# A change to a kernel

A Trainium2 kernel in Tile for eight cores. Each change is traced through the code before it is run; then its result is given, and at the end why.

## The reference

~~~python
import math
import jax, jax.numpy as jnp
from jax import lax
import numpy as np
D_MODEL = 1024
BATCH = 1
SEQ = 512
DEPTH = 1
CHUNK = 64
N_META = 16
QBLK = 128
SB_HEADS = 8
SB_HEAD_DIM = D_MODEL // SB_HEADS
DF_HEADS = 8
DF_HEAD_DIM = D_MODEL // (2 * DF_HEADS)
SB_W = SB_HEADS * SB_HEAD_DIM
DF_QK_W = DF_HEADS * 2 * DF_HEAD_DIM
DF_V_W = DF_HEADS * 2 * DF_HEAD_DIM
IN_W = 3 * SB_W + 2 * DF_QK_W + DF_V_W
D_FF = -(-(8 * D_MODEL) // (3 * 256)) * 256
EPS = 1e-6
kernel_name = 'hybrid_stickbreak_diffattn_block'
def rmsnorm(x, g):
    xf = x.astype(jnp.float32)
    y = xf * lax.rsqrt(jnp.mean(xf * xf, axis=-1, keepdims=True) + EPS)
    return (y * g.astype(jnp.float32)).astype(x.dtype)
def stick_breaking_block(q, k, v, qpos, kpos):
    z = jnp.einsum('bhqd,bhkd->bhqk', q, k).astype(jnp.float32) * (SB_HEAD_DIM ** -0.5)
    causal = kpos[None, :] < qpos[:, None]
    u = jnp.where(causal, jax.nn.log_sigmoid(-z), 0.0)
    rest = lax.cumsum(u, axis=3, reverse=True) - u
    log_a = jax.nn.log_sigmoid(z) + rest
    a = jnp.where(causal, jnp.exp(log_a), 0.0)
    return jnp.einsum('bhqk,bhkd->bhqd', a.astype(v.dtype), v)
def diff_attn_block(q, k, v, lam, slopes, qpos, kpos, qcid, kcid):
    s = jnp.einsum('bhcqd,bhckd->bhcqk', q, k).astype(jnp.float32) * (DF_HEAD_DIM ** -0.5)
    dist = jnp.abs(qpos[:, None] - kpos[None, :]).astype(jnp.float32)
    bias = -slopes[:, None, None] * dist
    mask = kcid[None, :] <= qcid[:, None]
    s = jnp.where(mask, s + bias[None, :, None], -jnp.inf)
    p = jax.nn.softmax(s, axis=-1)
    w = p[:, :, 0] - lam * p[:, :, 1]
    return jnp.einsum('bhqk,bhkd->bhqd', w.astype(v.dtype), v)
def setup_float32(seed: int = 0) -> dict:
    key = jax.random.key(0)
    ks = jax.random.split(key, 20)
    f32 = jnp.float32
    nrm = lambda k, shape, scale: (jax.random.normal(k, shape, f32) * scale)
    gain = lambda k, shape: 1.0 + 0.05 * jax.random.normal(k, shape, f32)
    return {
        'x': jax.random.normal(ks[0], (BATCH, SEQ, D_MODEL), f32),
        'meta': nrm(ks[1], (N_META, D_MODEL), 1.0),
        'norm_mix_g': gain(ks[2], (DEPTH, D_MODEL)),
        'w_in': nrm(ks[3], (DEPTH, D_MODEL, IN_W), D_MODEL ** -0.5),
        'w_gate': nrm(ks[4], (DEPTH, D_MODEL, 2 * D_MODEL), D_MODEL ** -0.5),
        'b_gate': nrm(ks[5], (DEPTH, 2 * D_MODEL), 0.1),
        'lam_q1': nrm(ks[6], (DEPTH, DF_HEAD_DIM), 0.1),
        'lam_k1': nrm(ks[7], (DEPTH, DF_HEAD_DIM), 0.1),
        'lam_q2': nrm(ks[8], (DEPTH, DF_HEAD_DIM), 0.1),
        'lam_k2': nrm(ks[9], (DEPTH, DF_HEAD_DIM), 0.1),
        'subln_g': gain(ks[10], (DEPTH, 2 * DF_HEAD_DIM)),
        'w_br_sb': nrm(ks[11], (DEPTH, SB_W, D_MODEL), SB_W ** -0.5),
        'w_br_df': nrm(ks[12], (DEPTH, DF_V_W, D_MODEL), DF_V_W ** -0.5),
        'w_out': nrm(ks[13], (DEPTH, D_MODEL, D_MODEL), D_MODEL ** -0.5),
        'norm_ffn_g': gain(ks[14], (DEPTH, D_MODEL)),
        'w_ffn_gate': nrm(ks[15], (DEPTH, D_MODEL, D_FF), D_MODEL ** -0.5),
        'w_ffn_up': nrm(ks[16], (DEPTH, D_MODEL, D_FF), D_MODEL ** -0.5),
        'w_ffn_down': nrm(ks[17], (DEPTH, D_FF, D_MODEL), D_FF ** -0.5),
        'norm_final_g': gain(ks[18], (D_MODEL,)),
    }
def reference_float32(x, meta, norm_mix_g, w_in, w_gate, b_gate, lam_q1, lam_k1, lam_q2, lam_k2,
              subln_g, w_br_sb, w_br_df, w_out, norm_ffn_g, w_ffn_gate, w_ffn_up,
              w_ffn_down, norm_final_g):
    B, S, D = x.shape
    L = N_META + S
    L_pad = -(-L // QBLK) * QBLK
    h = jnp.concatenate([
        jnp.broadcast_to(meta[None].astype(x.dtype), (B, N_META, D)),
        x,
        jnp.zeros((B, L_pad - L, D), x.dtype)], axis=1)
    pos = jnp.arange(L_pad)
    cid = jnp.where(pos < N_META, 0, (pos - N_META) // CHUNK + 1)
    slopes = jnp.exp2(-8.0 * (jnp.arange(DF_HEADS) + 1) / DF_HEADS).astype(jnp.float32)
    splits = [SB_W, 2 * SB_W, 3 * SB_W, 3 * SB_W + DF_QK_W, 3 * SB_W + 2 * DF_QK_W]
    for l in range(DEPTH):
        lam_init = 0.8 - 0.6 * math.exp(-0.3 * l)
        xn = rmsnorm(h, norm_mix_g[l])
        proj = xn @ w_in[l]
        sb_q, sb_k, sb_v, df_q, df_k, df_v = jnp.split(proj, splits, axis=-1)
        to_heads = lambda t, nh, dh: t.reshape(B, L_pad, nh, dh).transpose(0, 2, 1, 3)
        sq = to_heads(sb_q, SB_HEADS, SB_HEAD_DIM)
        sk = to_heads(sb_k, SB_HEADS, SB_HEAD_DIM)
        sv = to_heads(sb_v, SB_HEADS, SB_HEAD_DIM)
        dq = df_q.reshape(B, L_pad, DF_HEADS, 2, DF_HEAD_DIM).transpose(0, 2, 3, 1, 4)
        dk = df_k.reshape(B, L_pad, DF_HEADS, 2, DF_HEAD_DIM).transpose(0, 2, 3, 1, 4)
        dv = to_heads(df_v, DF_HEADS, 2 * DF_HEAD_DIM)
        lam = (jnp.exp(jnp.sum(lam_q1[l].astype(jnp.float32) * lam_k1[l].astype(jnp.float32)))
               - jnp.exp(jnp.sum(lam_q2[l].astype(jnp.float32) * lam_k2[l].astype(jnp.float32)))
               + lam_init)
        sb_blocks = []
        df_blocks = []
        for i in range(L_pad // QBLK):
            q0 = i * QBLK
            qe = q0 + QBLK
            lk = min(qe + CHUNK, L_pad)
            sb_blocks.append(stick_breaking_block(
                sq[:, :, q0:qe], sk[:, :, :qe], sv[:, :, :qe], pos[q0:qe], pos[:qe]))
            df_blocks.append(diff_attn_block(
                dq[:, :, :, q0:qe], dk[:, :, :, :lk], dv[:, :, :lk], lam, slopes,
                pos[q0:qe], pos[:lk], cid[q0:qe], cid[:lk]))
        o_sb = jnp.concatenate(sb_blocks, axis=2).transpose(0, 2, 1, 3).reshape(B, L_pad, SB_W)
        o_df = jnp.concatenate(df_blocks, axis=2)
        o_df = (rmsnorm(o_df, subln_g[l]) * (1.0 - lam_init)).transpose(0, 2, 1, 3).reshape(B, L_pad, DF_V_W)
        y_sb = o_sb @ w_br_sb[l]
        y_df = o_df @ w_br_df[l]
        gates = jax.nn.sigmoid(xn @ w_gate[l] + b_gate[l]).reshape(B, L_pad, 2, D)
        merged = gates[:, :, 0] * y_sb + gates[:, :, 1] * y_df
        h = h + merged @ w_out[l]
        hn = rmsnorm(h, norm_ffn_g[l])
        h = h + (jax.nn.silu(hn @ w_ffn_gate[l]) * (hn @ w_ffn_up[l])) @ w_ffn_down[l]
    y = rmsnorm(h, norm_final_g)
    return y[:, N_META:N_META + S]
_drawn_inputs = setup_float32
def setup_float32(seed=0):
    import zlib
    import numpy as np
    out = dict(_drawn_inputs(seed))
    spreads = {}
    factors = {'lam_q1': 172.336, 'lam_k2': 200.0, 'lam_k1': 8.0}
    for name, (base, spread) in spreads.items():
        noise = np.random.default_rng([zlib.crc32(name.encode()), seed]).standard_normal(out[name].shape)
        drawn = base * np.exp(spread * noise) if base else spread * noise
        out[name] = __import__('jax').numpy.asarray(drawn.astype(out[name].dtype))
    for name, factor in factors.items():
        out[name] = (out[name] * factor).astype(out[name].dtype)
    return out
def setup_inputs():
    return {k: jnp.asarray(v).astype(jnp.bfloat16) for k, v in setup_float32(0).items()}
def reference(**inputs):
    out = reference_float32(**{k: v.astype(jnp.float32) for k, v in inputs.items()})
    return jax.tree.map(lambda v: v.astype(jnp.bfloat16), out)
~~~

## The kernel

This version passes the check below. Lines that stand in the diff are not repeated here, as marked.

~~~python
# ... lines 1 to 3 stand in the diff
BF = mybir.dt.bfloat16
F32 = mybir.dt.float32
AF = mybir.ActivationFunctionType
ALU = mybir.AluOpType
AX = mybir.AxisListType
ENG = mybir.EngineType
ALL = ("core_a", "core_b", "hbm")
NEG = -1.0e30
EPS = 1e-6
LNEXP = "natural_log_exp_and_others"
def input_shard_spec():
    return {
        "w_gate": (None, None, ALL),
        "b_gate": (None, ALL),
        "w_ffn_gate": (None, None, ALL),
        "w_ffn_up": (None, None, ALL),
        "w_ffn_down": (None, ALL, None),
    }
def kernel(tc, ins, outs):
    nc = tc.nc
    V, S, G, T, Y = nc.vector, nc.scalar, nc.gpsimd, nc.tensor, nc.sync
    pid = nc.partition_id()
    x, meta = ins["x"], ins["meta"]
    HB = [(0, 128), (128, 128), (256, 96)]
# ... lines 28 to 41 stand in the diff
        r_rs = cp.tile([128, 8, 64], F32, name="r_rs")
        r_dn = [cp.tile([128, 2, 512], BF, name=f"r_dn{i}") for i in range(4)]
        r_y = cp.tile([128, 8, 512], BF, name="r_y")
        xt = [cp.tile([128, 1024], BF, name=f"xt{i}") for i in range(5)]
        vecs = cp.tile([32, 128], BF, name="vecs")
        V.memset(vecs[:], 0.0)
        wv = cp.tile([128, 8, 256], BF, name="wv", tag="u1")
        wgt = cp.tile([128, 8, 256], BF, name="wgt", tag="u2")
        w_in = {n: cp.tile([128, 8, 128], BF, name=f"w_{n}") for n in ("qs", "ks", "qd", "kd")}
        lamv = cp.tile([128, 4, 64], BF, name="lamv")
        def load_in(dst, s):
            Y.dma_start(out=dst, in_=ins["w_in"][0, :, bass.ds(pid * 128 + s * 1024, 128)].rearrange("(k p) c -> p k c", p=128))
        def load_full(name, tagged=None):
            t = cp.tile([128, 8, 1024], BF, name=f"w_{name}")
            for q in range(4):
                Y.dma_start(out=t[:, 2 * q:2 * q + 2, :],
                            in_=ins[name][0, 256 * q:256 * q + 256, :].rearrange("(k p) c -> p k c", p=128))
            return t
        with tc.manual_schedule(engines={ENG.SP}):
            Y.dma_start(out=xt[0][16:128, :], in_=x[0, 0:112, :])
            Y.dma_start(out=xt[0][0:16, :], in_=meta[:, :])
            Y.dma_start(out=vecs[0:8, :], in_=ins["norm_mix_g"][0].rearrange("(k p) -> k p", p=128))
            Y.dma_start(out=xt[1][:], in_=x[0, 112:240, :])
            Y.dma_start(out=xt[2][:], in_=x[0, 240:368, :])
            Y.dma_start(out=xt[3][:], in_=x[0, 368:496, :])
            Y.dma_start(out=xt[4][0:16, :], in_=x[0, 496:512, :])
            load_in(w_in["ks"][:], 1)
            load_in(w_in["qs"][:], 0)
            load_in(w_in["qd"][:], 3)
            load_in(w_in["kd"][:], 4)
            load_in(wv[:, :, 0:128], 2)
            load_in(wv[:, :, 128:256], 5)
            Y.dma_start(out=vecs[8:16, :], in_=ins["norm_ffn_g"][0].rearrange("(k p) -> k p", p=128))
            Y.dma_start(out=vecs[16:18, :], in_=ins["b_gate"][0].rearrange("(k p) -> k p", p=128))
            Y.dma_start(out=vecs[18:19, :], in_=ins["subln_g"][:, :])
            for i, n in enumerate(("lam_q1", "lam_k1", "lam_q2", "lam_k2")):
                Y.dma_start(out=lamv[:, i, :], in_=ins[n][0:1, :].to_broadcast([128, 64]))
            Y.dma_start(out=wgt[:], in_=ins["w_gate"][0].rearrange("(k p) c -> p k c", p=128))
            xo = cp.tile([64, 1024], BF, name="xo")
            Y.dma_start(out=xo[:], in_=x[0, bass.ds(pid * 64, 64), :])
            gfin = cp.tile([32, 512], BF, name="gfin")
            for h in range(2):
                Y.dma_start(out=gfin[16 * h:16 * h + 16, :],
                            in_=ins["norm_final_g"][512 * h:512 * h + 512].unsqueeze(0).to_broadcast([16, 512]))
# ... lines 86 to 93 stand in the diff
        G.memset(onesf[:], 1.0)
        idf = cp.tile([128, 128], F32, name="idf")
        V.tensor_copy(idf[:], idb[:])
        epst = cp.tile([128, 1], F32, name="epst")
        V.memset(epst[:], EPS)
# ... lines 99 to 105 stand in the diff
        nones = cp.tile([128, 128], BF, name="nones")
        G.memset(nones[:], -1.0)
        ntri = cp.tile([128, 128], BF, name="ntri")
        G.affine_select(out=ntri[:], in_=nones[:], pattern=[[-1, 128]], compare_op=ALU.is_gt,
                        fill=0.0, base=0, channel_multiplier=1)
        zer = cp.tile([128, 144], BF, name="zer")
        G.memset(zer[:], 0.0)
        cmask = cp.tile([128, 144], BF, name="cmask")
        G.affine_select(out=cmask[:], in_=zer[:], pattern=[[1, 144]], compare_op=ALU.is_gt,
                        fill=NEG, base=0, channel_multiplier=-1)
        vv = cp.tile([128, 5, 256], BF, name="vv")
        G.memset(vv[:, 4, :], 0.0)
        ks = cp.tile([128, 640], BF, name="ks")
        G.memset(ks[:, 528:640], 0.0)
        stab = cp.tile([128, 8], F32, name="stab")
        for h in range(8):
            G.memset(stab[:, h:h + 1], 2.0 ** -(h + 1))
        slope = cp.tile([128, 1], F32, name="slope")
        G.tensor_copy(slope[:], stab[:, bass.ds(pid, 1)])
        qa = [cp.tile([128, 512], BF, name=f"qa{c}") for c in range(2)]
        ka = [cp.tile([128, 528], BF, name=f"ka{c}") for c in range(2)]
        G.memset(ka[0][64:128, :], 0.0)
        G.memset(ka[0][64:65, 256:512], 256.0)
        G.memset(ka[0][64:65, 512:528], 512.0)
        G.iota(ka[0][96:97, 0:512], pattern=[[0, 2], [1, 256]], base=0, channel_multiplier=0, allow_small_or_imprecise_dtypes=True)
        G.iota(ka[0][96:97, 512:528], pattern=[[1, 16]], base=0, channel_multiplier=0, allow_small_or_imprecise_dtypes=True)
        G.tensor_copy(ka[1][64:97, :], ka[0][64:97, :])
        for c in range(2):
            G.tensor_copy(qa[c][64:97, :], slope[64:97, 0:1].to_broadcast([33, 512]))
        dist = cp.tile([128, 128], F32, name="dist")
        G.iota(dist[:], pattern=[[1, 128]], base=0, channel_multiplier=-1, allow_small_or_imprecise_dtypes=True)
        G.tensor_scalar(dist[:], dist[:], 0.0, -2.0, op0=ALU.max, op1=ALU.mult)
        corr = cp.tile([128, 128], BF, name="corr")
        G.tensor_scalar(corr[:], dist[:], slope[:, 0:1], None, op0=ALU.mult)
        G.memset(corr[0:64, 64:128], NEG)
        onesb = cp.tile([128, 128], BF, name="onesb")
        G.memset(onesb[:], 1.0)
        G.memset(hbz[:], 0.0)
        G.memset(zsel[:], 0.0)
        emod = cp.tile([128, 16], F32, name="emod")
        G.tensor_copy(emod[:], idf[:, 0:16])
        for r in range(1, 8):
            G.tensor_tensor(out=emod[:], in0=emod[:], in1=idf[:, 16 * r:16 * r + 16], op=ALU.add)
        pair = cp.tile([32, 2, 16], F32, name="pair")
        for h in range(2):
            G.tensor_copy(zsel[:, h, 16 * h:16 * h + 16], emod[:])
            G.tensor_scalar(pair[:, h, :], emod[0:32, :], 2.0 ** -10, None, op0=ALU.mult)
        def rsqrt(out, in_, n):
            S.activation(out, in_, AF.Ln, bias=epst[0:n, 0:1])
            S.activation(out, out, AF.Exp, scale=-0.5)
# ... lines 156 to 162 stand in the diff
                cc.wait_inc(cc.sems[i], inc, acquire=[out])
            S.preload_act_table_set(LNEXP)
            xg = cp.tile([128, 8, 528], BF, name="xg", tag="u3")
            rstd = cp.tile([128, 5], F32, name="rstd")
            rbc = cp.tile([128, 528], F32, name="rbc")
# ... lines 168 to 176 stand in the diff
            def nrow(i):
                return 128 if i < 4 else 16
            def x_stage(i):
                n = nrow(i)
                pt = bank((128, 8, 128), BF)
                for k in range(8):
                    T.transpose(pt[:, k, 0:n], xt[i][0:n, 128 * k:128 * k + 128], idb[0:n, 0:n])
                V.tensor_tensor(out=xg[:, :, 128 * i:128 * i + n], in0=pt[:, :, 0:n],
                                in1=vtm[:].unsqueeze(2).to_broadcast([128, 8, n]), op=ALU.mult)
                junk = wp.tile([128, 1024], BF, name="junk", tag="junk")
                S.activation(junk[0:n, :], xt[i][0:n, :], AF.Square, scale=1.0 / 32, accum_out=ssq[0:n, i:i + 1])
            def v_stage(i):
                n = nrow(i)
                pvv = bank((128, 256))
                for k in range(8):
                    T.matmul(pvv[0:n, :], lhsT=xg[:, k, 128 * i:128 * i + n], rhs=wv[:, k, :],
                             start=k == 0, stop=k == 7)
                V.tensor_scalar(vv[0:n, i, :], pvv[0:n, :], rstd[0:n, i:i + 1], None, op0=ALU.mult)
            for i in range(5):
                x_stage(i)
            rsqrt(rstd[:], ssq[:], 128)
            dg = cp.tile([128, 5, 128], F32, name="dg", tag="s_dn3")
            V.tensor_tensor(out=dg[:], in0=idf[:].unsqueeze(1).to_broadcast([128, 5, 128]),
                            in1=rstd[:].unsqueeze(2).to_broadcast([128, 5, 128]), op=ALU.mult)
            def proj(w, lo_, n):
                p = bank()
                for k in range(8):
                    T.matmul(p[:, 0:n], lhsT=w[:, k, :], rhs=xg[:, k, lo_:lo_ + n], start=k == 0, stop=k == 7)
                return p
            qs = cp.tile([128, 512], BF, name="qs")
            pks = [proj(w_in["ks"], 264 * a, 264) for a in range(2)]
            pr = bank2()
            for i in range(5):
                n = nrow(i)
                T.matmul(pr[:, i // 4, 128 * (i % 4):128 * (i % 4) + n], lhsT=onesf[0:n, :], rhs=dg[0:n, i, 0:n], start=True, stop=True,
                         skip_group_check=True)
            S.copy(rbc[:, 0:512], pr[:, 0, :])
            S.copy(rbc[:, 512:528], pr[:, 1, 0:16])
            S.preload_act_table_set("softplus")
            pqs = proj(w_in["qs"], 16, 512)
            for a in range(2):
                V.tensor_tensor(out=ks[:, 264 * a:264 * a + 264], in0=pks[a][:, 0:264], in1=rbc[:, 264 * a:264 * a + 264], op=ALU.mult)
            V.scalar_tensor_tensor(out=qs[:], in0=pqs[:], scalar=128.0 ** -0.5, in1=rbc[:, 16:528], op0=ALU.mult, op1=ALU.mult)
            p = proj(w_in["qd"], 16, 512)
            for c in range(2):
                V.scalar_tensor_tensor(out=qa[c][0:64, :], in0=p[64 * c:64 * c + 64, :], scalar=0.125,
                                       in1=rbc[64 * c:64 * c + 64, 16:528], op0=ALU.mult, op1=ALU.mult)
            q0 = [0, 112, 240, 368, 496]
            zt0 = bank()
            zt12 = bank2()
            zt = [zt0[:], zt12[:, 0, :], zt12[:, 1, :]]
            place = [(0, 0), (1, 0), (2, 0), (2, 272), (1, 400)]
            spf = [cp.tile([128, 512], F32, name=f"spf{i}", tag=f"v{i}") for i in range(3)]
            spb = [cp.tile([128, 512], BF, name=f"spb{i}") for i in range(3)]
            la = [cp.tile([128, 512], F32, name=f"la{i}", tag=f"y{i}") for i in range(3)]
            aT = [cp.tile([128, 512], BF, name=f"aT{i}") for i in range(3)]
            width = [512, 416, 416]
            def zs(tiles, j, lo_=0):
                b, o = place[j]
                return tiles[b][:, o + lo_:o + 512 - q0[j]]
            for j in (1, 2, 3, 4, 0):
                n = 512 - q0[j]
                T.matmul(zs(zt, j), lhsT=ks[:, 128 * j:128 * j + 128], rhs=qs[:, q0[j]:512], start=j <= 2, stop=False, skip_group_check=True)
                b, o = place[j]
                m0, m = (16, 112) if j == 0 else (0, min(128, n))
                T.matmul(zt[b][:, o:o + m], lhsT=idb[:], rhs=cmask[:, m0:m0 + m], start=False, stop=True, skip_group_check=True)
            for b in (1, 2, 0):
                S.activation(spf[b][:, 0:width[b]], zt[b][:, 0:width[b]], AF.Softplus)
                V.tensor_copy(spb[b][:, 0:width[b]], spf[b][:, 0:width[b]])
            S.preload_act_table_set(LNEXP)
            for a in range(2):
                p = proj(w_in["kd"], 264 * a, 264)
                for c in range(2):
                    V.tensor_tensor(out=ka[c][0:64, 264 * a:264 * a + 264], in0=p[64 * c:64 * c + 64, 0:264],
                                    in1=rbc[64 * c:64 * c + 64, 264 * a:264 * a + 264], op=ALU.mult)
            T.transpose(pv[:], vecs[:], idb[0:32, 0:32])
            V.tensor_copy(vt[:], pv[:])
            gsub = cp.tile([128, 1], F32, name="gsub")
            V.tensor_scalar(gsub[:], vt[:, 18:19], 0.8, None, op0=ALU.mult)
            lsum = cp.tile([128, 2], F32, name="lsum")
            lj = wp.tile([128, 64], F32, name="lj")
            for c in range(2):
                V.scalar_tensor_tensor(out=lj[:], in0=lamv[:, 2 * c, :], scalar=1.0, in1=lamv[:, 2 * c + 1, :],
                                       op0=ALU.mult, op1=ALU.mult, accum_out=lsum[:, c:c + 1])
            lex = cp.tile([128, 2], F32, name="lex")
            S.activation(lex[:], lsum[:], AF.Exp)
            nlam = cp.tile([128, 1], F32, name="nlam")
            V.scalar_tensor_tensor(out=nlam[:], in0=lex[:, 1:2], scalar=-0.2, in1=lex[:, 0:1], op0=ALU.add, op1=ALU.subtract)
            s_df = cp.tile([128, 512], BF, name="s_df")
            st = [{} for _ in range(4)]
            def df_scores(i):
                n = 144 + 128 * i
                n1 = min(n, 512)
                d0 = n - 128
                dn = n1 - d0
                sc = bank2()
                rem = bank((128, 2, 16)) if i == 3 else None
                for c in range(2):
                    ql = qa[c][0:97, 128 * i:128 * i + 128]
                    T.matmul(sc[:, c, 0:n1], lhsT=ql, rhs=ka[c][0:97, 0:n1], start=True, stop=False, skip_group_check=True)
                    T.matmul(sc[:, c, d0:n1], lhsT=idb[:], rhs=corr[:, 0:dn], start=False, stop=True, skip_group_check=True)
# ... lines 278 to 284 stand in the diff
                    V.tensor_tensor(out=nmx[:, 0:2], in0=nmx[:, 0:2], in1=nmx[:, 2:4], op=ALU.min)
                st[i].update(n=n, n1=n1, sc=sc, rem=rem, nmx=nmx)
# ... lines 287 to 298 stand in the diff
                V.reciprocal(rd[:], den[:, 0:2])
                V.tensor_tensor(out=rd[:, 1:2], in0=rd[:, 1:2], in1=nlam[:], op=ALU.mult)
# ... lines 301 to 308 stand in the diff
                wT = wp.tile([128, 5, 128], BF, name="wT")
                pw = bank((128, 4, 128))
                pw2 = bank((128, 128)) if nt == 5 else None
                for t in range(nt):
                    m = 128 if t < nt - 1 else 16
                    dst = pw[0:m, t, :] if t < 4 else pw2[0:m, :]
                    for c in range(2):
# ... lines 316 to 322 stand in the diff
                nt, wT = s["nt"], s["wT"]
                pod = bank((128, 128))
                for t in range(nt):
                    m = 128 if t < nt - 1 else 16
                    T.matmul(pod[:], lhsT=wT[0:m, t, :], rhs=vv[0:m, t, 128:256], start=t == 0, stop=t == nt - 1)
                oss = wp.tile([128, 2], F32, name="oss")
                oj = wp.tile([128, 128], F32, name="oj")
                S.activation(oj[:], pod[:], AF.Square, scale=128.0 ** -0.5, accum_out=oss[:, 0:1])
                rsqrt(oss[:, 1:2], oss[:, 0:1], 128)
                on = wp.tile([128, 128], BF, name="on")
                V.tensor_scalar(on[:], pod[:], oss[:, 1:2], None, op0=ALU.mult)
                s.update(on=on)
            def df_fin(i):
                pot = bank((128, 128), BF)
                T.transpose(pot[:], st[i]["on"][:], idb[:])
                V.tensor_scalar(s_df[:, 128 * i:128 * i + 128], pot[:], gsub[:, 0:1], None, op0=ALU.mult)
            v_stage(0)
            df_scores(3)
            df_exp(3)
            for j in (1, 2, 3, 4, 0):
                for j2 in range(j, 5):
                    T.matmul(zs(zt, j, q0[j2] - q0[j]), lhsT=(ntri if j2 == j else nones)[:], rhs=zs(spb, j2),
                             start=False, stop=j2 == 4, skip_group_check=True)
            for b in (1, 2, 0):
                V.tensor_tensor(out=la[b][:, 0:width[b]], in0=zt[b][:, 0:width[b]], in1=spf[b][:, 0:width[b]], op=ALU.subtract)
                S.activation(aT[b][:, 0:width[b]], la[b][:, 0:width[b]], AF.Exp)
            v_stage(1)
# ... lines 350 to 419 stand in the diff
                    T.matmul(ph[:, m, :], lhsT=wo[:, k, 128 * m:128 * m + 128], rhs=mb[:, k, :], start=False, stop=False, skip_group_check=True)
            s_hn = [cp.tile([128, 4, 64], BF, name=f"s_hn{h}") for h in range(2)]
            hsq = cp.tile([128, 8, 64], BF, name="hsq")
            pss = bank((128, 64))
            for h in range(2):
                hs = slice(4 * h, 4 * h + 4)
                for m in range(4 * h, 4 * h + 4):
                    for k in range(4, 8):
                        T.matmul(ph[:, m, :], lhsT=wo[:, k, 128 * m:128 * m + 128], rhs=mb[:, k, :], start=False, stop=k == 7, skip_group_check=True)
# ... lines 429 to 436 stand in the diff
            with tc.issue_after(cc.last_trigger.ins):
                wfd = cp.tile([128, 3, 1024], BF, name="wfd")
                G.dma_start(out=wfd[:, 0:2, :], in_=ins["w_ffn_down"][0, 0:256, :].rearrange("(k p) c -> p k c", p=128))
                G.dma_start(out=wfd[0:96, 2, :], in_=ins["w_ffn_down"][0, 256:352, :])
# ... lines 441 to 455 stand in the diff
                    for k in range(4 * half, 4 * half + 4):
# ... lines 457 to 474 stand in the diff
                                in0=acc[b][1][0:m, :].rearrange("p (r i a) -> p r i a", r=8, a=16),
                                in1=sg[0:m, :].rearrange("p (r i a) -> p r i a", r=8, a=16), op=ALU.mult)
            S.preload_act_table_set(LNEXP)
            V.memset(ssf[:], 0.0)
# ... lines 479 to 494 stand in the diff
            pf = []
            def residual(i):
                pf.append(bank())
                for h in range(2):
                    for k in range(4):
                        T.matmul(pf[i][0:32, 128 * k:128 * k + 128], lhsT=hbz[:, h, k, i, :], rhs=idb[:],
                                 start=h == 0 and k == 0, stop=False, skip_group_check=True)
            def final_sum(i):
                p = pf[i][0:32, :]
                for h in range(2):
                    T.matmul(p, lhsT=zsel[:, h, :], rhs=r_dn[i][:, h, :], start=False, stop=h == 1, skip_group_check=True)
                fj = wp.tile([32, 512], BF, name="fj", tag="gt")
# ... lines 507 to 513 stand in the diff
                V.scalar_tensor_tensor(out=s_y[pr_, :], in0=pf[i][0:32, :], scalar=rf[:, 0:1], in1=gfin[:], op0=ALU.mult, op1=ALU.mult)
                send(10 + i, r_y[pr_, :, :], s_y[pr_, :], repeat="R p f -> S p R f")
                for h in range(2):
                    Y.dma_start(out=ov[i, h], in_=r_y[32 * i + 16 * h:32 * i + 16 * h + 16, :, :])
            down(0, (0, 1))
            down(1, (0, 1))
            down(0, (2,))
            exchange(0)
            down(1, (2,))
            exchange(1)
            down(2, (0, 1, 2))
            exchange(2)
            residual(0)
# ... lines 527 to 534 stand in the diff
~~~

## The check

Each version is built for the chip and then run in the instruction-level simulator with its race detector on. The run must end, and the outputs must be finite and agree with the reference within bounds. A version can fail by a data race, a semaphore race, a deadlock, NaN or inf, wrong values, a read of memory that it has not written, or a refusal by the build. The simulator fills memory that was never written with NaN and refuses most reads of bytes that still belong to an earlier tile. Tile gives a tile its slot at its first write; tiles of one tag take their slots in the order in which the code first writes them, while other ready work may be reordered; a deadlock over slots is found when the kernel is built.

## Change 1, to the kernel above

~~~diff
--- before.py
+++ after.py
@@ -1,3 +1,4 @@
+from contextlib import ExitStack
 import concourse.bass as bass
 from concourse import mybir
 from concourse.masks import make_identity
@@ -28,14 +29,15 @@
     with (
         tc.sbuf_pool(name="const", bufs=1) as cp,
         tc.sbuf_pool(name="work", bufs=2) as wp,
-        tc.psum_pool(name="ps", bufs=4) as pp,
-        tc.psum_pool(name="ps2", bufs=2) as pp2,
     ):
+        psum = ExitStack()
+        pp = psum.enter_context(tc.psum_pool(name="ps", bufs=4))
+        pp2 = psum.enter_context(tc.psum_pool(name="ps2", bufs=2))
         def bank(shape=(128, 512), dt=F32):
             return pp.tile(list(shape), dt, name="bank", tag="bank")
         def bank2(shape=(128, 2, 512), dt=F32):
             return pp2.tile(list(shape), dt, name="bank2", tag="bank2")
-        r_gate = cp.tile([128, 8, 2, 64], BF, name="r_gate")
+        r_gate = cp.tile([128, 2, 8, 64], BF, name="r_gate")
         r_sb = cp.tile([128, 8, 64], BF, name="r_sb")
         r_df = cp.tile([128, 8, 64], BF, name="r_df")
         r_hn = [cp.tile([128, 8, 4, 64], BF, name=f"r_hn{h}") for h in range(2)]
@@ -86,8 +88,6 @@
             wbs = load_full("w_br_sb")
             wbd = load_full("w_br_df")
             wo = load_full("w_out")
-            wfg = cp.tile([128, 8, 352], BF, name="wfg")
-            Y.dma_start(out=wfg[:], in_=ins["w_ffn_gate"][0].rearrange("(k p) c -> p k c", p=128))
         idb = cp.tile([128, 128], BF, name="idb")
         make_identity(nc, idb[:])
         onesf = cp.tile([128, 128], F32, name="onesf")
@@ -99,7 +99,7 @@
         zsel = cp.tile([128, 2, 32], BF, name="zsel")
         hbz = cp.tile([128, 2, 4, 4, 32], BF, name="hbz")
         ssf = cp.tile([32, 4], F32, name="ssf")
-        junkb = cp.tile([128, 512], BF, name="junkb", tag="y0")
+        junkb = cp.tile([128, 512], BF, name="junkb")
         V.memset(junkb[:], 0.0)
         ssq = cp.tile([128, 5], F32, name="ssq")
         V.memset(ssq[:], 1.0)
@@ -156,7 +156,7 @@
         with tc.collective(
             replica_groups=[list(range(8))],
             shared_outs=[t[:] for t in (r_gate, r_sb, r_df, *r_hn, r_rs, *r_dn, r_y)],
-            sems=14,
+            sems=15,
         ) as cc, tc.manual_schedule(engines={ENG.PE, ENG.Activation}):
             def send(i, out, in_, **kw):
                 inc = cc.remote_dma_broadcast_einops(out, in_, remote_sem=cc.sems[i], **kw)
@@ -168,9 +168,11 @@
             vt = cp.tile([128, 32], F32, name="vt")
             gmix, gffn, bg = vt[:, 0:8], vt[:, 8:16], vt[:, 16:18]
             vtm = cp.tile([128, 8], F32, name="vtm")
-            pwarm = bank2()
-            for _ in range(6):
-                T.matmul(pwarm[:, 0, :], lhsT=junkb[:, 0:128], rhs=junkb[:], start=True, stop=True)
+            def warm(n):
+                pw_ = bank2()
+                for _ in range(n):
+                    T.matmul(pw_[:, 0, :], lhsT=junkb[:, 0:128], rhs=junkb[:], start=True, stop=True)
+            warm(5)
             pv = bank((128, 32), BF)
             T.transpose(pv[:, 0:8], vecs[0:8, :], idb[0:8, 0:8])
             V.tensor_copy(vtm[:], pv[:, 0:8])
@@ -278,7 +280,7 @@
                     if i == 3:
                         T.matmul(rem[:, c, :], lhsT=ql, rhs=ka[c][0:97, 512:528], start=True, stop=False, skip_group_check=True)
                         T.matmul(rem[:, c, :], lhsT=idb[:], rhs=corr[:, dn:128], start=False, stop=True, skip_group_check=True)
-                nmx = wp.tile([128, 4], F32, name="nmx")
+                nmx = wp.tile([128, 4], F32, name="nmx", bufs=4)
                 V.tensor_reduce(out=nmx[:, 0:2], in_=sc[:, :, 0:n1], axis=AX.X, op=ALU.max, negate=True)
                 if i == 3:
                     V.tensor_reduce(out=nmx[:, 2:4], in_=rem[:], axis=AX.X, op=ALU.max, negate=True)
@@ -287,12 +289,15 @@
             def df_exp(i):
                 s = st[i]
                 n1, nmx, rem, sc = s["n1"], s["nmx"], s["rem"], s["sc"]
-                pe = wp.tile([128, 2, 528], BF, name="pe", tag="pe")
-                den = wp.tile([128, 4], F32, name="den")
+                pe = wp.tile([128, 2, 528], BF, name="pe", tag="pe", bufs=4)
+                den = wp.tile([128, 4], F32, name="den", bufs=4)
                 for c in range(2):
                     S.activation(pe[:, c, 0:n1], sc[:, c, 0:n1], AF.Exp, bias=nmx[:, c:c + 1], accum_out=den[:, c:c + 1])
                     if i == 3:
                         S.activation(pe[:, c, 512:528], rem[:, c, :], AF.Exp, bias=nmx[:, c:c + 1], accum_out=den[:, 2 + c:3 + c])
+                s.update(pe=pe, den=den)
+            def df_norm(i):
+                den = st[i]["den"]
                 if i == 3:
                     V.tensor_tensor(out=den[:, 0:2], in0=den[:, 0:2], in1=den[:, 2:4], op=ALU.add)
                 rd = wp.tile([128, 2], F32, name="rd")
@@ -301,8 +306,9 @@
                 dgs = wp.tile([128, 2, 128], BF, name="dgs")
                 for c in range(2):
                     V.tensor_scalar(dgs[:, c, :], idb[:], rd[:, c:c + 1], None, op0=ALU.mult)
-                s.update(pe=pe, dgs=dgs)
+                st[i].update(dgs=dgs)
             def df_trans(i):
+                df_norm(i)
                 s = st[i]
                 pe, dgs = s["pe"], s["dgs"]
                 nt = i + 2
@@ -316,7 +322,7 @@
                         T.matmul(dst, lhsT=pe[:, c, 128 * t:128 * t + m], rhs=dgs[:, c, :], start=c == 0, stop=c == 1)
                 nf = nt - 1
                 V.tensor_copy(wT[:, 0:nf, :], pw[:, 0:nf, :])
-                S.copy(wT[0:16, nf, :], pw[0:16, nf, :] if nf < 4 else pw2[0:16, :])
+                V.tensor_copy(wT[0:16, nf, :], pw[0:16, nf, :] if nf < 4 else pw2[0:16, :])
                 s.update(wT=wT, nt=nt)
             def df_out(i):
                 s = st[i]
@@ -350,70 +356,82 @@
             df_scores(2)
             df_exp(2)
             v_stage(2)
-            df_trans(3)
             v_stage(3)
             v_stage(4)
+            df_scores(1)
+            df_exp(1)
+            df_trans(3)
             po = bank()
             for j in range(5):
                 T.matmul(po[:, q0[j]:512], lhsT=vv[:, j, 0:128], rhs=zs(aT, j), start=j == 0, stop=j == 4, skip_group_check=True)
             s_sb = cp.tile([128, 512], BF, name="s_sb")
             V.tensor_copy(s_sb[:], po[:])
             send(0, r_sb[:], s_sb[:].rearrange("p (s t) -> p s t", s=8), rearrange="R p S t -> S p R t")
-            s_gate = cp.tile([128, 8, 2, 64], BF, name="s_gate")
-            def gate_proj(j):
-                p = proj(wgt[:, :, 128 * j:128 * j + 128], 16, 512)
+            s_gate = [cp.tile([128, 8, 64], BF, name=f"s_gate{j}") for j in range(2)]
+            pgt = {}
+            def gate_proj(j, half):
+                if half == 0:
+                    pgt[j] = bank()
+                for k in range(4 * half, 4 * half + 4):
+                    T.matmul(pgt[j][:], lhsT=wgt[:, k, 128 * j:128 * j + 128], rhs=xg[:, k, 16:528], start=k == 0, stop=k == 7, skip_group_check=True)
+            def gate_fin(j):
                 gt = wp.tile([128, 512], F32, name="gt", tag="gt")
-                V.tensor_tensor(out=gt[:], in0=p[:], in1=rbc[:, 16:528], op=ALU.mult)
+                V.tensor_tensor(out=gt[:], in0=pgt[j][:], in1=rbc[:, 16:528], op=ALU.mult)
                 V.tensor_scalar(gt[:], gt[:], bg[:, j:j + 1], -80.0, op0=ALU.add, op1=ALU.max)
-                return gt
-            def gate_fin(j, gt):
                 S.activation(gt[:], gt[:], AF.Exp, scale=-1.0)
                 S.activation(gt[:], gt[:], AF.Ln, bias=onesf[:, 0:1])
-                S.activation(s_gate[:, :, j, :], gt[:].rearrange("p (s t) -> p s t", s=8), AF.Exp, scale=-1.0)
-            df_scores(1)
-            df_exp(1)
+                S.activation(s_gate[j][:], gt[:].rearrange("p (s t) -> p s t", s=8), AF.Exp, scale=-1.0)
+            def gate_send(j):
+                send((2, 14)[j], r_gate[:, j, :, :], s_gate[j][:], rearrange="R p S t -> S p R t")
+            df_scores(0)
+            df_exp(0)
             df_out(3)
             df_trans(2)
-            g0 = gate_proj(0)
-            df_scores(0)
-            df_exp(0)
-            gate_fin(0, g0)
+            gate_proj(0, 0)
+            gate_proj(0, 1)
+            df_fin(3)
+            df_out(2)
             df_trans(1)
-            df_out(2)
-            df_fin(3)
-            g1 = gate_proj(1)
+            gate_fin(0)
+            gate_send(0)
+            df_trans(0)
             df_out(1)
-            df_trans(0)
             df_fin(2)
+            gate_proj(1, 0)
             df_out(0)
-            gate_fin(1, g1)
-            send(2, r_gate[:], s_gate[:], rearrange="R p S j t -> S p R j t")
+            gate_proj(1, 1)
             df_fin(1)
-            gate = r_gate[:].rearrange("p r j t -> p (r j) t")
-            pys = bank((128, 8, 64))
+            gate_fin(1)
             def branch(py, w, r, ms):
                 for m in ms:
                     for k in range(8):
                         T.matmul(py[:, m % py.shape[1], :], lhsT=w[:, k, 128 * m:128 * m + 128], rhs=r[:, k, :], start=k == 0, stop=k == 7)
+            pys = bank((128, 8, 64))
             branch(pys, wbs, r_sb, range(4))
             df_fin(0)
             send(1, r_df[:], s_df[:].rearrange("p (s t) -> p s t", s=8), rearrange="R p S t -> S p R t")
+            gate_send(1)
             with tc.issue_after(cc.last_trigger.ins):
+                wfg = cp.tile([128, 8, 352], BF, name="wfg")
+                G.dma_start(out=wfg[:], in_=ins["w_ffn_gate"][0].rearrange("(k p) c -> p k c", p=128))
                 wfu = cp.tile([128, 8, 352], BF, name="wfu")
                 G.dma_start(out=wfu[:], in_=ins["w_ffn_up"][0].rearrange("(k p) c -> p k c", p=128))
             branch(pys, wbs, r_sb, range(4, 8))
-            mg0 = cp.tile([128, 8, 64], F32, name="mg0", tag="v0")
-            V.tensor_tensor(out=mg0[:], in0=gate[:, 0:8, :], in1=pys[:], op=ALU.mult)
             ph = bank((128, 8, 64))
             for m in range(8):
                 T.matmul(ph[:, m, :], lhsT=xo[:, 128 * m:128 * m + 128], rhs=idb[0:64, 0:64], start=m == 0, stop=False, skip_group_check=True)
+            mg0 = cp.tile([128, 8, 64], F32, name="mg0", tag="v0")
+            V.tensor_tensor(out=mg0[:].rearrange("p (r j) t -> p r j t", j=2), in0=r_gate[:, :, 0:4, :].rearrange("p j r t -> p r j t"),
+                            in1=pys[:].rearrange("p (r j) t -> p r j t", j=2), op=ALU.mult)
             mb = cp.tile([128, 8, 64], BF, name="mb")
             for h in range(2):
                 hs = slice(4 * h, 4 * h + 4)
                 pyd = bank((128, 4, 64))
                 branch(pyd, wbd, r_df, range(4 * h, 4 * h + 4))
                 mg1 = wp.tile([128, 4, 64], F32, name="mg1")
-                V.tensor_tensor(out=mg1[:], in0=gate[:, 8 + 4 * h:12 + 4 * h, :], in1=pyd[:], op=ALU.mult)
+                V.tensor_tensor(out=mg1[:].rearrange("p (r j) t -> p r j t", j=2),
+                                in0=r_gate[:, :, 4 + 2 * h:6 + 2 * h, :].rearrange("p j r t -> p r j t"),
+                                in1=pyd[:].rearrange("p (r j) t -> p r j t", j=2), op=ALU.mult)
                 V.tensor_tensor(out=mb[:, hs, :], in0=mg0[:, hs, :], in1=mg1[:], op=ALU.add)
             for k in range(4):
                 for m in range(8):
@@ -429,8 +447,10 @@
                 V.tensor_tensor(out=s_hn[h][:], in0=ph[:, hs, :], in1=gffn[:, hs].unsqueeze(2).to_broadcast([128, 4, 64]), op=ALU.mult)
                 send(3 + h, r_hn[h][:], s_hn[h][:], repeat="R p k t -> S p R k t")
                 S.activation(hsq[:, hs, :], ph[:, hs, :], AF.Square, scale=1.0 / 32)
+            warm(4)
             for k in range(8):
                 T.matmul(pss[:], lhsT=onesb[:], rhs=hsq[:, k, :], start=k == 0, stop=k == 7)
+            warm(4)
             hr = cp.tile([128, 64], F32, name="hr")
             rsqrt(hr[:], pss[:], 128)
             send(5, r_rs[:], hr[:], repeat="R p t -> S p R t")
@@ -441,15 +461,13 @@
             for h in range(2):
                 V.tensor_copy(hbz[:, h, :, :, 16 * h:16 * h + 16], ph[:, 4 * h:4 * h + 4, :].rearrange("p k (i a) -> p k i a", a=16))
             S.preload_act_table(AF.Silu)
+            psum.close()
+            pp = psum.enter_context(tc.psum_pool(name="ps3", bufs=8))
             hid = cp.tile([128, 3, 512], BF, name="hid", tag="u3")
             rs = r_rs[:].rearrange("p r t -> p (r t)")
             acc = []
             for b in range(3):
-                if b < 2:
-                    t = bank2()
-                    acc.append((t[:, 0, :], t[:, 1, :]))
-                else:
-                    acc.append((bank()[:], bank()[:]))
+                acc.append((bank()[:], bank()[:]))
             def ffn(b, half):
                 o, m = HB[b]
                 for w, t in zip((wfg, wfu), acc[b]):
@@ -457,18 +475,16 @@
                         T.matmul(t[0:m, :], lhsT=w[:, k, o:o + m], rhs=r_hn[half][:, :, k % 4, :], start=k == 0, stop=k == 7, skip_group_check=True)
             for b in range(3):
                 ffn(b, 0)
-            rp = cp.tile([1, 4, 8, 16], F32, name="rp")
-            V.tensor_copy(rp[:], r_rs[0:1, :, :].rearrange("p r (i a) -> p i r a", a=16))
-            prc = bank((128, 4))
+            rcol = cp.tile([128, 4], F32, name="rcol")
+            rj = wp.tile([128, 8, 16], F32, name="rj", tag="gt")
             for i in range(4):
-                T.matmul(prc[:, i:i + 1], lhsT=rp[0:1, i, :, :].rearrange("p r a -> p (r a)"), rhs=onesf[0:1, 0:1],
-                         start=True, stop=True, skip_group_check=True)
-            rcol = cp.tile([128, 4], F32, name="rcol")
-            V.tensor_copy(rcol[:], prc[:])
+                V.scalar_tensor_tensor(out=rj[:], in0=r_rs[:, :, 16 * i:16 * i + 16], scalar=1.0,
+                                       in1=idf[:].rearrange("p (r a) -> p r a", a=16), op0=ALU.mult, op1=ALU.mult,
+                                       accum_out=rcol[:, i:i + 1])
             for b, (o, m) in enumerate(HB):
                 ffn(b, 1)
                 tg = wp.tile([128, 512], F32, name="tg", tag="gt")
-                sg = wp.tile([128, 512], F32, name="sg", tag="pe")
+                sg = wp.tile([128, 512], F32, name="sg", tag="pe", bufs=4)
                 V.tensor_tensor(out=tg[0:m, :], in0=acc[b][0][0:m, :], in1=rs[0:m, :], op=ALU.mult)
                 S.activation(sg[0:m, :], tg[0:m, :], AF.Silu)
                 V.tensor_tensor(out=hid[0:m, b, :].rearrange("p (i r a) -> p r i a", r=8, a=16),
@@ -479,16 +495,16 @@
             pds = {}
             def down(i, bs):
                 if i not in pds:
-                    pds[i] = bank2()
+                    pds[i] = (bank(), bank())
                 for h in range(2):
                     for b in bs:
                         o, m = HB[b]
-                        T.matmul(pds[i][:, h, :], lhsT=hid[0:m, b, 128 * i:128 * i + 128], rhs=wfd[0:m, b, 512 * h:512 * h + 512],
+                        T.matmul(pds[i][h][:], lhsT=hid[0:m, b, 128 * i:128 * i + 128], rhs=wfd[0:m, b, 512 * h:512 * h + 512],
                                  start=b == 0, stop=b == 2, skip_group_check=True)
             def exchange(i):
                 s_dn = cp.tile([128, 2, 512], BF, name=f"s_dn{i}", tag=("u1", "u2", "v1", "v2")[i])
-                V.tensor_scalar(s_dn[:, 0, :], pds[i][:, 0, :], rcol[:, i:i + 1], None, op0=ALU.mult)
-                S.activation(s_dn[:, 1, :], pds[i][:, 1, :], AF.Copy, scale=rcol[:, i:i + 1])
+                V.tensor_scalar(s_dn[:, 0, :], pds[i][0][:], rcol[:, i:i + 1], None, op0=ALU.mult)
+                S.activation(s_dn[:, 1, :], pds[i][1][:], AF.Copy, scale=rcol[:, i:i + 1])
                 send(6 + i, r_dn[i][:], s_dn[:], rearrange="R (S a) h f -> S (R a) h f")
             s_y = cp.tile([128, 512], BF, name="s_y")
             ov = outs[0][0].rearrange("(r i a) (h f) -> i h a r f", i=4, a=16, h=2)
@@ -507,7 +523,7 @@
                 S.activation(fj[:], p, AF.Square, accum_out=ssf[:, i:i + 1])
             def final_out(i):
                 pr_ = slice(32 * i, 32 * i + 32)
-                pq = bank2((32, 1))
+                pq = bank((32, 1))
                 T.matmul(pq[:], lhsT=pair[:].rearrange("p h a -> p (h a)"), rhs=ssf[:, i:i + 1], start=True, stop=True)
                 rf = wp.tile([32, 1], F32, name="rf")
                 rsqrt(rf[:], pq[:], 32)
@@ -527,8 +543,14 @@
             final_sum(0)
             down(3, (0, 1, 2))
             exchange(3)
+            residual(1)
+            final_sum(1)
             final_out(0)
-            for i in range(1, 4):
-                residual(i)
-                final_sum(i)
-                final_out(i)
+            residual(2)
+            final_sum(2)
+            final_out(1)
+            residual(3)
+            final_out(2)
+            final_sum(3)
+            final_out(3)
+            psum.close()
~~~

### Trace

1. Hunks in order.
   - `ExitStack` import. PSUM pools `ps` (4 one-bank slots) and `ps2` (2 two-bank slots) go on a stack. `r_gate` becomes [p, j, r, t].
   - `wfg` leaves the SP queue. `junkb` loses tag `y0`. Semaphores go from 14 to 15. `pwarm` becomes `warm(n)`.
   - `nmx`, `pe`, `den` get 4 slots. `df_norm` is split out. The `wT` tail copy moves from ScalarE to VectorE.
   - The middle is reordered: gate projections in halves, two gate sends (sems 2 and 14), `wfg` by GpSimd, new gate views.
   - `warm(4)` runs twice around `pss`. `psum.close()` is followed by pool `ps3` of 8 banks; `acc`, `pds`, `pq` use it.
   - `rcol` comes from a VectorE diagonal extract. The tail is interleaved.

2. Gate layout. Core r owns gate columns 256r to 256r+255, so global block 2r+j. The first gate is blocks 0..7, meaning r = 0..3. `r_gate[:, :, 0:4, :].rearrange("p j r t -> p r j t")` meets `mg0` split as "(r j)", so m = 2r+j. For h = 0, `4 + 2 * h:6 + 2 * h` gives r = 4, 5, blocks 8..11, matching m = 0..3; h = 1 gives r = 6, 7. All sides are [128, 4 or 2, 2, 64], with only `pys` or `pyd` in PSUM. The values agree.

3. Sends. `(2, 14)[j]` writes `r_gate[:, j, :, :]`, shape [128, 8, 64], the shape of the `r_sb` send. Indices in use are 0, 1, 2, 14, 3, 4, 5, 6–9 and 10–13: fifteen, each used once, against `sems=15`. Could one wait be met by the other half's increments? Each half has its own semaphore and its own acquired slice, and the reads of both halves follow both `gate_send` calls in the text.

4. PSUM slots in the middle, four `bank` slots. Write order: pw3, pw2 of i=3, po, pod3, pw(2), pgt0, pot3, pod2, pw(1), pw(0), pod1, pot2, pgt1, pod0, pot1, pys, pot0, ph, pyd0, pyd1, pss.
   - First: pw3, its tail, po and pod3 fill four. pw(2) needs one back; pw3 goes after VectorE's `wT` copy, which needs only PE work already issued.
   - Middle: pgt0, pot3, pod2, pw(1) can be live together. `pgt[0]` is freed by the `gt` multiply after `gate_proj(0, 1)`, already on PE. pot3 needs only `gsub`; pod2 needs the Square and `on`, which stand before `gate_fin(0)` on ScalarE.
   - Last: pys and ph stay live while pyd0 and pyd1 come; pot0 is freed by the `s_df` scale. pys is freed by `mg0`, which needs both gate halves, and both are sent before any PE instruction that depends on them. pss takes a freed slot.

   No tile waits for a later PE instruction.

5. `bank2` slots: sc3, sc2, sc1, sc0. sc1 wants the slot of sc3, read last in `df_exp(3)`, earlier on ScalarE. sc0 wants that of sc2, freed by `df_exp(2)`. `warm(4)` then takes slots of finished scores. It is written on PE alone, into banks apart from pss, so pss's group is not cleared by its `start`.

6. Two-slot work tags. `wT` of i=1 needs `df_out(3)`, earlier on PE; `wT` of i=0 needs `df_out(2)`, which precedes `df_trans(0)`. `on` of i=1 needs `df_fin(3)`, and of i=0 needs `df_fin(2)`; both precede. `dgs` and `rd` follow the same chain. `pe`, with four slots, holds i = 3, 2, 1, 0 at once; later `sg` asks for the same `bufs=4`, so the tag is consistent. `gt` carries gate, `rj`, `tg`, `fj` in turn with readers ahead.

7. Gate accumulation. `pgt[j]` starts at k=0 and ends at k=7, with other matmuls between the halves of j=1. The Trainium skill's PSUM page says a starting matmul clears written bits over its own bank only; `df_out(0)` writes a different live slot, so the partial sum survives.

8. `rcol`. For p = 16r+a, `idf` viewed as (r a) is 1 only at (r, a), so the accumulated sum is `r_rs[p, r, 16i+a]`. Does every partition hold the row? `pss` is built with `onesb`, giving the same sum on all 128 partitions; `hr` is [128, 64], and `send(5...)` repeats it whole. This equals the removed `rp` transpose. Operands are SBUF fp32 starting at partition 0, the same instruction form as `lsum`.

9. The pool change. `bank` reads `pp` from the enclosing function at call time, so it uses `ps3` after the reassignment. Remaining `bank2` calls after the close: `acc`, `pds` and `pq` are all converted. Are old tiles read later? `ph`'s last printed reader is the `hbz` copy before the close, and `pss` is read by `rsqrt(hr...)`. Accesses and releases of old tiles are tracked, so the new tiles wait on them.

10. `ps3` counts. acc takes 6 and pds0 takes 2, making 8. pds1 needs acc 0, freed by its `hid` multiply before `down`. pds2 takes acc 1, pf0 one of acc 2; pds3 fits after `exchange(0)`. Then pf1, pq, pf2, pq, pf3, pq fit easily. On ScalarE, `final_sum(0)`'s Square precedes `exchange(3)`, and `final_out(0)` follows `final_sum(1)`; each `r_dn` awaited was sent earlier on every core.

11. SBUF bytes per partition. Const pool:
   - Received tiles 30720, `xt` 10240, `w_in` 8192, `wv` and `wgt` 8192, three full weights 49152, giving 106496.
   - `wfg`, `wfu` 11264, `wfd` 6144, `xo`, `gfin`, `lamv`, `vecs` 3840, giving 127744.
   - `xg`, `rbc`, `dg` 13120, `spf`, `spb`, `la`, `aT` 18432, giving 159296.
   - `vv`, `ks`, `qs`, `qa`, `ka` 9024, `hbz`, `zsel`, `junkb` 3200, constants and masks 3520, giving 175040.
   - `s_df`, `s_sb`, `s_gate`, `mb`, `s_hn`, `hsq`, `s_y`, `hr` 8448, small vectors about 750, giving 184238.

   Work pool: junk 4096, pe 8448, gt 4096, wT 2560, mg1 2048, dgs, oj, on, lj 3072, small 448: 24768. Total about 209006, against about 208 KiB. It fits by nearly 4 KiB; unprinted tiles cannot be added.

12. `junkb` off `y0`: the memset precedes all warm matmuls, and `la0` now owns `y0` alone. `wfg` is written by the GpSimd DMA before `ffn` in the text, so the read is ordered. The `wT` tail on VectorE reads PSUM and writes SBUF bf16, which is legal.

13. Weighing. No fault followed. The riskiest access is `ps3` over banks just left by `ps` and `ps2`; it closes on `hbz`'s copies of `ph` standing before `psum.close()`, with late binding of `pp`. Remaining doubt lies in pool closing inside the collective block and in the space margin. The forecast is a pass.

Verdict before the run: it passes the check (chance of passing: 82 in 100).

### Result

The version passed the check.

## Why change 1 passed

A near version gave wrong values:

~~~text
AssertionError: relative error 2.740909e-01 > 2e-2
assert 0.2740909000661635 < 0.02
~~~

From that version to this one:

~~~diff
--- before.py
+++ after.py
@@ -38,5 +38,5 @@
         def bank2(shape=(128, 2, 512), dt=F32):
             return pp2.tile(list(shape), dt, name="bank2", tag="bank2")
-        r_gate = [cp.tile([128, 8, 64], BF, name=f"r_gate{j}") for j in range(2)]
+        r_gate = cp.tile([128, 2, 8, 64], BF, name="r_gate")
         r_sb = cp.tile([128, 8, 64], BF, name="r_sb")
         r_df = cp.tile([128, 8, 64], BF, name="r_df")
@@ -156,5 +156,5 @@
         with tc.collective(
             replica_groups=[list(range(8))],
-            shared_outs=[t[:] for t in (*r_gate, r_sb, r_df, *r_hn, r_rs, *r_dn, r_y)],
+            shared_outs=[t[:] for t in (r_gate, r_sb, r_df, *r_hn, r_rs, *r_dn, r_y)],
             sems=15,
         ) as cc, tc.manual_schedule(engines={ENG.PE, ENG.Activation}):
@@ -383,5 +383,5 @@
                 S.activation(s_gate[j][:], gt[:].rearrange("p (s t) -> p s t", s=8), AF.Exp, scale=-1.0)
             def gate_send(j):
-                send((2, 14)[j], r_gate[j][:], s_gate[j][:], rearrange="R p S t -> S p R t")
+                send((2, 14)[j], r_gate[:, j, :, :], s_gate[j][:], rearrange="R p S t -> S p R t")
             df_scores(0)
             df_exp(0)
@@ -422,5 +422,6 @@
                 T.matmul(ph[:, m, :], lhsT=xo[:, 128 * m:128 * m + 128], rhs=idb[0:64, 0:64], start=m == 0, stop=False, skip_group_check=True)
             mg0 = cp.tile([128, 8, 64], F32, name="mg0", tag="v0")
-            V.tensor_tensor(out=mg0[:], in0=r_gate[0][:], in1=pys[:], op=ALU.mult)
+            V.tensor_tensor(out=mg0[:].rearrange("p (r j) t -> p r j t", j=2), in0=r_gate[:, :, 0:4, :].rearrange("p j r t -> p r j t"),
+                            in1=pys[:].rearrange("p (r j) t -> p r j t", j=2), op=ALU.mult)
             mb = cp.tile([128, 8, 64], BF, name="mb")
             for h in range(2):
@@ -429,5 +430,7 @@
                 branch(pyd, wbd, r_df, range(4 * h, 4 * h + 4))
                 mg1 = wp.tile([128, 4, 64], F32, name="mg1")
-                V.tensor_tensor(out=mg1[:], in0=r_gate[1][:, hs, :], in1=pyd[:], op=ALU.mult)
+                V.tensor_tensor(out=mg1[:].rearrange("p (r j) t -> p r j t", j=2),
+                                in0=r_gate[:, :, 4 + 2 * h:6 + 2 * h, :].rearrange("p j r t -> p r j t"),
+                                in1=pyd[:].rearrange("p (r j) t -> p r j t", j=2), op=ALU.mult)
                 V.tensor_tensor(out=mb[:, hs, :], in0=mg0[:, hs, :], in1=mg1[:], op=ALU.add)
             for k in range(4):
~~~

The easiest place to go wrong was which global gate block each received slice holds. `"b_gate": (None, ALL)` and the same split of `w_gate` give core r 256 of 2048 columns, so its j-th 128 columns are global block 2r+j. `gate_send` puts them at `r_gate[:, j, r, :]`. The multiply for the first gate needs blocks 0 to 7, all from cores 0 to 3. `r_gate[:, :, 0:4, :].rearrange("p j r t -> p r j t")`, matched against `mg0` and `pys` split as "(r j)", pairs m = 2r+j with the right slice. `r_gate[:, :, 4 + 2 * h:6 + 2 * h, :]` takes blocks 8 to 11, then 12 to 15, for the second.

The near version used `r_gate[0][:]` as the first gate and `r_gate[1][:, hs, :]` as the second. Slot m of the first held block 2m instead of m; slot m of the second held 2m+1 instead of 8+m. Only m = 0 of the first and m = 7 of the second were right. The gates stay finite, so the outcome is a value error, "relative error 2.740909e-01 > 2e-2". The differing lines are these views and the tile layout behind them, which pins the cause. The deciding rule comes from the code: the shard split against the block order of the `w_br_sb` and `w_br_df` outputs.

On a chip. No chip run of this version is shown, and a pass in the simulator leaves that open.

The trace in hindsight. Step 2 decided it: block 2r+j, with r = 0..3 for the first gate and r = 4..7 for the second, recounted and correct.

One false detail: step 4 puts "the Square and `on`" "on ScalarE"; `V.tensor_scalar(on[:], pod[:], ...)` runs on VectorE. The slot argument still stands, since `on` does not depend on `gate_fin(0)`.

Step 11's figures add up to 209006, with about 3,800 bytes to spare. Its "about 750" is an estimate, and the unprinted tiles it leaves open do not exist, since every left-out line of the kernel stands in the diff. The result settles that the build found space. It also settles the doubt about closing the pools inside the collective block. Step 3's fifteen semaphore indices recount correctly. Step 10's last list leaves out a fourth `pq`, that of `final_out(3)`; its conclusion stands, since even four `pf` and four `pq` tiles make eight.

To carry over. When a gathered buffer is re-laid out from (core, part) to (part, core), work out which global column block each slice holds from the shard split, and check every consumer's view against it block by block. In the near version the first and the last of the sixteen blocks were right, and the fourteen between them were wrong.
